# A change to a kernel

A Trainium2 kernel in raw Bass for eight cores. Each change is traced through the code before it is run; then its result is given, and at the end why.

## The inputs

From the reference program:

~~~python
D_MODEL = 1024
BATCH = 8
SEQ = 2048
DEPTH = 1
DEC_BATCH = 128
DEC_SEQ = 8
PAST_LEN = 16384
PAGE_SIZE = 128
D_A = D_MODEL
D_B = D_MODEL
K_A = 3
K_B = 31
PLE_DIM = 256
EPS = 1e-6
LN_EPS = 1e-5
SPLITS = [D_A, 2 * D_A, 3 * D_A, 4 * D_A,
          4 * D_A + D_B, 4 * D_A + 2 * D_B, 4 * D_A + 3 * D_B,
          4 * D_A + 3 * D_B + D_MODEL]
D_IN = 4 * D_A + 3 * D_B + 2 * D_MODEL
kernel_name = "hybrid_shortconv_conformer_conv_decoder_step"
def setup_inputs(seed: int = 0) -> dict:
    key = jax.random.key(seed)
    ks = jax.random.split(key, 24)
    f32 = jnp.float32
    def nrm(k, shape, scale):
        return jax.random.normal(k, shape, f32) * scale
    return {
        "x_prompt": nrm(ks[0], (BATCH, SEQ, D_MODEL), 1.0),
        "x_sample": nrm(ks[1], (DEC_BATCH, DEC_SEQ, D_MODEL), 1.0),
        "state_conv_a": nrm(ks[2], (DEPTH, DEC_BATCH, K_A - 1, D_A), 1.0),
        "state_conv_b": nrm(ks[3], (DEPTH, DEC_BATCH, K_B - 1, D_B), 0.5),
        "p_prompt": nrm(ks[4], (DEPTH, BATCH, SEQ, PLE_DIM), 1.0),
        "p_sample": nrm(ks[5], (DEPTH, DEC_BATCH, DEC_SEQ, PLE_DIM), 1.0),
        "g_mix": 1.0 + nrm(ks[6], (DEPTH, D_MODEL), 0.02),
        "w_in": nrm(ks[7], (DEPTH, D_MODEL, D_IN), D_MODEL ** -0.5),
        "w_conv_a": nrm(ks[8], (DEPTH, K_A, D_A), K_A ** -0.5),
        "w_out_a": nrm(ks[9], (DEPTH, D_A, D_MODEL), D_A ** -0.5),
        "w_conv_b": nrm(ks[10], (DEPTH, K_B, D_B), K_B ** -0.5),
        "b_conv_b": nrm(ks[11], (DEPTH, D_B), 0.02),
        "ln_g": 1.0 + nrm(ks[12], (DEPTH, D_B), 0.02),
        "ln_b": nrm(ks[13], (DEPTH, D_B), 0.02),
        "w_out_b": nrm(ks[14], (DEPTH, D_B, D_MODEL), D_B ** -0.5),
        "w_o": nrm(ks[15], (DEPTH, D_MODEL, D_MODEL), D_MODEL ** -0.5),
        "w_pe": nrm(ks[16], (DEPTH, PLE_DIM, D_MODEL), PLE_DIM ** -0.5),
        "g_ple": 1.0 + nrm(ks[17], (DEPTH, D_MODEL), 0.02),
        "w_pg": nrm(ks[18], (DEPTH, D_MODEL, D_MODEL), D_MODEL ** -0.5),
        "g_final": 1.0 + nrm(ks[19], (D_MODEL,), 0.02),
    }
~~~

## The kernel

This version passes the check below. Parts that the changes do not touch are left out, as marked.

~~~python
import contextlib
import numpy as np
import concourse.bass as bass
import concourse.mybir as mybir
from concourse.bass_utils import run_bass_kernel_spmd
F32 = mybir.dt.float32
BF16 = mybir.dt.bfloat16
AF = mybir.ActivationFunctionType
ALU = mybir.AluOpType
D = 1024
NCH = 8
EPS = 1e-6
LN_EPS = 1e-5
NTOK = 2176
NTB = 1152
V_GMIX, V_GPLE, V_BCONV, V_LNG, V_LNB = 0, 8, 16, 24, 32
V_WCA = 40
NV = 64
BLOCKS = [
    dict(row0=0, t0=0, wb=288, pb=256),
    dict(row0=1152, t0=512, wb=512, pb=512),
]
NP = 512
# ... lines 24 to 35 stand in the diff
NTA = 5
BORDER = [7, 0, 1, 2, 3, 4, 5, 6]
# ... lines 38 to 51 left out
        self.bi, self.row0, self.wb, self.pb = bi, blk["row0"], blk["wb"], blk["pb"]
        self.sw = self.wb - self.pb
        self.U = NP // self.pb
        self.uw = 2 * self.wb
        self.n = self.U * self.wb
        self.N = 2 * self.n
        self.last = bi == len(BLOCKS) - 1
        self.nt = self.N // 128
# ... lines 60 to 62 left out
    def pcols(self, a):
        return a[:, :, 0:self.pb]
    def scols(self, a):
        return a[:, :, self.pb:self.wb]
# ... lines 67 to 82 left out
class Queue:
    def __init__(self, e, sems, tally, done):
        self.e, self.sems, self.tally, self.done, self.seen = e, sems, tally, done, {}
    def wait_ge(self, *steps):
        for step in steps:
            if step is not None:
                sem, n = self.tally.value(step)
                if self.seen.get(sem, 0) < n:
                    self.seen[sem] = n
                    self.e.wait_ge(self.sems[sem], n)
    def inc(self, *steps):
        self.tally.mark(self.done, 1, steps)
        return self.sems[self.done], 1
    def landed(self, sem, *steps):
        self.tally.mark(sem, 16, steps)
        return self.sems[sem], 16
# ... lines 99 to 111 left out
class Steps:
    def __init__(self, q, tally):
# ... lines 114 to 123 stand in the diff
    out_proj = out_res = out_turn = emb = emb_act = emb_act_half = emb_add = final_scale = last_add = last_scale = state_out = nothing
def walk(v):
    left, weights = v.left, v.tally.weights
    blocks = [Block(i) for i in range(len(BLOCKS))]
    count = dict(unit=0, stat=0, pair=0, tmp=0, wdif=0)
    pairs = [0, 1, 2, 3]
    def new(what):
# ... lines 131 to 137 left out
    def emptied(un, *steps):
        left["ps", un[1]] = left["ps", un[1] + 1] = steps
    ring = dict(nl=0, nd=0, done=set())
# ... lines 141 to 146 left out
    def wuse(nm, j, c0=0):
        t = len(v.used)
        v.used.append((nm, c0, j))
        if weights:
            if t >= ring["nl"]:
                pump(NRING)
            assert t < ring["nl"] and weights[t] == (nm, c0, j)
        return t
    def wfree(t, *steps):
        left["ring", t % NRING] = steps
        ring["done"].add(t)
        while ring["nd"] in ring["done"]:
            ring["nd"] += 1
        pump()
# ... lines 161 to 187 left out
    def stat(src, after, half=False, sink=None):
# ... lines 189 to 201 left out
    def do_block(B):
        bi, U, nt, last = B.bi, B.U, B.nt, B.last
        nxt = [] if last else blocks[bi + 1].tiles
        count["tmp"] = count["wdif"] = 0
        ntmp = TW // B.uw
        def talloc():
            return new("tmp") % ntmp
        def tleft(t, *steps):
            left["tmp", t] = steps
        def product8(un, t, u, sis=(0, 1), src="u"):
            for si in sis:
                v.product(B, un, t, src, u, si)
        def proj(t, u, src="u"):
# ... lines 215 to 217 left out
        def halves(t, src, u, un):
            for si in range(2):
                for q in range(2):
# ... lines 221 to 227 stand in the diff
        def mm(un):
            return "mm", un[0], 1
# ... lines 230 to 241 left out
        def glu(j, u, bv, bg):
            t = talloc()
            v.glu(B, j, u, bv, bg, t)
            done = "glu", B.bi, j, u
            tleft(t, done)
# ... lines 247 to 263 stand in the diff
            if j == 0:
                v.square_sum(B, j, p, None)
# ... lines 266 to 274 left out
        def layer_stats():
# ... lines 276 to 344 left out
        def weight_sums(c0, ja, jb):
            ca, cb = c0 if type(c0) is tuple else (c0, c0)
            ta, tb = wuse("in", ja, ca), wuse("in", jb, cb)
            i = new("wdif") % 2
            d = ("wx" if ca != cb else "wd", i)
            v.weight_sums(B, (c0, ja), ta, tb, d)
            gw[c0, ja] = ta, tb, d
        def seven(key, keep, evac, fill, mid, order=(1, 0)):
# ... lines 353 to 386 left out
        def seven_gates(c0, ja, jb, fill, mid):
            ga, gb = tget(c0 == 8 or ja == 7), tget(c0 == 8 or jb == 7)
            key = c0, ja
# ... lines 390 to 399 left out
        def glu_late(j):
            t = wuse("in", j, 5)
            bg = proj(t, 0)
            wfree(t, mm(bg))
            glu(j, 0, held2[j], bg)
# ... lines 405 to 412 stand in the diff
            bh, bc = proj(th, 0), proj(tc, 0)
            short_s(j, 0, bh, bc)
            wfree(th, mm(bh))
# ... lines 416 to 419 left out
            def fill():
# ... lines 421 to 429 left out
            def mid(end):
# ... lines 431 to 472 left out
        tg, tah, ready = {}, {}, {}
# ... lines 474 to 595 left out
        def emb(ti, split=False):
# ... lines 597 to 618 left out
        if bi == 0:
# ... lines 620 to 687 left out
            turn(7, 5)
            half(0, 1, [0])
# ... lines 690 to 697 stand in the diff
            v.glu_out(B, 0)
# ... lines 699 to 704 left out
            v.glu_out(B, 1)
# ... lines 706 to 711 stand in the diff
            v.half_sums(B, 0)
# ... lines 713 to 723 left out
        for j in range(2, NCH):
# ... lines 725 to 734 stand in the diff
            if j < 5:
                v.half_sums(B, (0, 1, 3)[j - 2])
        flush(pend_taps)
        if bi:
            lru = [0, 2, 1, 3]
        else:
            flush(pend_sums)
            conv(6)
            c = count["pair"]
            lru = [pairs[(c + i) % 4] for i in range(4)]
# ... lines 745 to 755 stand in the diff
            tmp_to_pool(left, B, i)
# ... lines 757 to 764 left out
        use_pairs(*o0)
# ... lines 766 to 771 stand in the diff
        use_pairs(1)
# ... lines 773 to 844 left out
        got = out_proj(1)
# ... lines 846 to 875 left out
    for B in blocks:
        do_block(B)
def tmp_to_pool(left, B, i):
    key = "own", (i // 2 if B.U == 2 else i)
    left[key] = left.get(key, ()) + left.get(("tmp", i), ())
def emit(nc, tally):
    def din(name, shape):
        return nc.dram_tensor(name, shape, F32, kind="ExternalInput").ap()
    def dout(name, shape):
        return nc.dram_tensor(name, shape, F32, kind="ExternalOutput").ap()
# ... lines 886 to 897 stand in the diff
    vecs_d = din("vecs", [128, NV])
    gfin_d = din("gfin", [128, D])
    gmix_d = din("gmix", [128, D])
    y_d = dout("y", [NTOK, D])
# ... lines 902 to 912 stand in the diff
        idb = sb("idb", [128, 128], BF16)
        onesf = sb("onesf", [128, 32], F32)
# ... lines 915 to 920 left out
        uT = sb("uT", [128, NCH, NTB], BF16)
        yaT = sb("yaT", [128, NCH, NTB], BF16)
# ... lines 923 to 931 stand in the diff
        pT = regb[:, 2 * D:2 * D + 2 * NTB].rearrange("p (q t) -> p q t", t=NTB)
# ... lines 933 to 943 stand in the diff
        xs = [xsa[:, D * i:D * i + D] for i in range(NXS)]
# ... lines 945 to 954 left out
        pgo = [t[:, 12 * HMAX:12 * HMAX + D] for t in (xsb, mis)]
# ... lines 956 to 958 left out
        tmp = sb("tmp", [128, TW], F32)
# ... lines 960 to 963 left out
        vkeeps = [sb(f"vkeep{i}", [128, 2, 64], F32)[:] for i in range(3)]
        skeep = sb("skeep", [128, NCH, 34], F32)
        ps = st.enter_context(nc.psum_tensor("ps", [128, 8, 512], F32))
        psb = ps.bitcast(BF16)
        sem = {nm: st.enter_context(nc.semaphore(nm)) for nm in SEMAPHORES}
        def pp(B, un):
            return ps[:, un[1]:un[1] + 2, 0:B.wb]
        def tmp_at(B, t):
            return tmp[:, B.uw * t:B.uw * t + B.uw]
# ... lines 973 to 984 left out
        def vcol(off, j=0):
            return vecs[:, off + j:off + j + 1]
# ... lines 987 to 990 left out
        def shifted(rows, w, step, n):
            return bass.AP(tensor=rows.tensor, offset=rows.offset, ap=[[NG * w, 32], [step, 4], [1, n]])
# ... lines 993 to 1016 left out
        class Tensor(Steps):
# ... lines 1018 to 1021 left out
            def turn(self, i, b):
                q = self.q
                q.wait_ge("idb", ("xo", i), *self.left.get(("ps", b), ()))
                for k in range(NCH):
                    mm = q.e.transpose(out=psb[:, b, k * 128:(k + 1) * 128], in_=xo[i % 4][:, k * 128:(k + 1) * 128],
                                       identity=idb[:])
                mm.then_inc(*q.inc(("turned", i)))
            def product(self, B, un, t, src, u, si, part=None):
                q, b = self.q, un[1] + si
                ks = range(NCH) if part is None else range(4 * part, 4 * part + 4)
                c0 = B.uw * u + B.wb * si
# ... lines 1033 to 1036 left out
                if src == "u":
                    q.wait_ge(*[("uT", B.bi, i) for i in range(c0 // 128, (c0 + B.wb + 127) // 128)])
                for k in ks:
                    if src != "u":
                        q.wait_ge((src, B.bi, k, u if src == "ya" else B.U - 1))
                    mm = q.e.matmul(ps[:, b, 0:B.wb], lhsT=ring[t % NRING][:, 128 * k:128 * k + 128],
                                    rhs=of[:, k, c0:c0 + B.wb], start=(k == 0), stop=(k == NCH - 1))
# ... lines 1044 to 1061 stand in the diff
                                                start=(st == 0), stop=(st == 1),
                                                tile_position=(0, 32 * cg), skip_group_check=True)
                    mm.then_inc(*q.inc(("cvr", bi, j, i), *([("cv", bi, j)] if i == len(parts) - 1 else [])))
            def layer_stats(self, B, un, lt):
                q, w = self.q, B.N // 4
                for i, (src, nm) in enumerate(((accs, "accs"), (accq, "accq"))):
                    q.wait_ge("onesf", (nm, B.bi, 7, 0), (nm, B.bi, 7, 1), *self.left.get(("ps", un[1] + i), ()))
# ... lines 1069 to 1073 left out
            def seven(self, B, at, p, b, wsrc, usrc, s, first):
                q, bi, wb = self.q, B.bi, B.wb
                c0 = wb * s
# ... lines 1077 to 1144 left out
        class Scalar(Steps):
            def begin(self):
# ... lines 1147 to 1150 left out
            def stat(self, k, src, after, half, sink):
                q = self.q
                of = {"x0": x0, "xs": xsh, "A": Abuf, "B": Bbuf}[src[0]][src[1]]
                to = junk if sink is None else xn[sink]
                q.wait_ge(*after, *(self.left.get("junk", ()) if sink is None else ()))
                if sink is not None:
                    q.wait_ge(*self.left.get(("us", 0), ()))
                q.e.activation(out=h2(to), in_=of, func=AF.Square, accum_out=ssq[:, k:k + 1]).then_inc(*q.inc(("sq", k)))
            def scale_x0(self, i, k, act):
# ... lines 1160 to 1164 left out
            def glu(self, B, j, u, bv, bg, t):
                q = self.q
# ... lines 1167 to 1193 stand in the diff
                if j == 0:
                    q.wait_ge(*self.left.get("accq", ()))
# ... lines 1196 to 1198 left out
                to = tmp_at(B, t) if type(t) is int else tile(B, t)
                q.wait_ge(*self.left.get(("tmp", t) if type(t) is int else t[0:2], ()))
                q.e.activation(out=to[:, 0:B.n], in_=cbuf[:, j, r0:r0 + B.n], func=AF.Square) \
                    .then_inc(*q.inc(("cc", B.bi, j, p)))
            def layer_stats(self, B, un, lt):
                q, w, bi = self.q, B.N // 4, B.bi
                t = tile(B, lt)
                tm, tv, ts = t[:, 0:w], t[:, w:2 * w], t[:, 2 * w:4 * w]
# ... lines 1207 to 1306 left out
        class Vector(Steps):
# ... lines 1308 to 1316 left out
            def scale_x0(self, i, k, act):
# ... lines 1318 to 1324 left out
            def turn(self, i, b):
                q = self.q
                q.wait_ge("vecs", ("turned", i))
                q.e.tensor_tensor(out=uT[:, :, 128 * i:128 * i + 128],
                                  in0=psb[:, b, :].rearrange("p (k t) -> p k t", t=128),
                                  in1=vecs[:, V_GMIX:V_GMIX + 8].unsqueeze(2).to_broadcast([128, NCH, 128]),
                                  op=ALU.mult).then_inc(*q.inc(("uT", 0, i)))
            def glu(self, B, j, u, bv, bg, t):
                q, gj, v = self.q, 8 * B.bi + j, j % 2
                tg, pv, keep = B.two(tmp_at(B, t)), pp(B, bv), vkeeps[j % 3]
                q.wait_ge(("mm", bv[0], 1), ("glu.t", B.bi, j, u))
# ... lines 1336 to 1344 stand in the diff
                                               op0=ALU.add, op1=ALU.mult)
# ... lines 1346 to 1354 stand in the diff
                if B.last:
                    one = q.e.scalar_tensor_tensor(
# ... lines 1357 to 1378 stand in the diff
                if j == 0:
                    return
# ... lines 1381 to 1384 left out
                q.e.tensor_tensor(out=accs[:, cols], in0=cbuf[:, 0, cols] if j == 1 else accs[:, cols],
                                  in1=cbuf[:, j, cols], op=ALU.add).then_inc(*q.inc(("accs", bi, j, p)))
# ... lines 1387 to 1389 left out
            def layer_stats(self, B, un, lt):
# ... lines 1391 to 1395 left out
            def short_s(self, B, j, u, bh, bc, t):
# ... lines 1397 to 1401 left out
                one = q.e.tensor_tensor(out=B.rows(sext[:, :, 1:1 + NPOS], u), in0=B.split(pc), in1=B.split(th), op=ALU.mult)
# ... lines 1403 to 1433 left out
            def branch_z(self, B, j, u, bz, bb, t):
                q, tz = self.q, B.two(tmp_at(B, t))
                q.wait_ge(("mm", bb[0], 1), ("zs", B.bi, j, u))
                q.e.tensor_tensor(out=tz, in0=pp(B, bb), in1=tz, op=ALU.mult).then_inc(*q.inc(("z", B.bi, j, u)))
            def half_sums(self, B, k):
# ... lines 1439 to 1442 left out
                q.wait_ge(*[("uT", B.bi, i) for i in range(B.nt)], *self.left.get(("us", 1 - B.bi), ()))
# ... lines 1444 to 1446 left out
            def weight_sums(self, B, key, ta, tb, d):
                q = self.q
                name = "gw", B.bi, *key
                d0, d1, d2 = dif[d[0]][d[1]]
# ... lines 1451 to 1457 stand in the diff
                q.e.tensor_tensor(out=W[:, 0:512], in0=W[:, 512:D], in1=W[:, 0:512], op=ALU.subtract) \
                    .then_inc(*q.inc((*name, 2)))
                q.wait_ge((*name, 1))
                q.e.tensor_tensor(out=d2, in0=A[:, 512:D], in1=d1, op=ALU.subtract).then_inc(*q.inc((*name, 3)))
            def seven_plus(self, B, at, n, to, b, kp):
                q, wb = self.q, B.wb
# ... lines 1464 to 1534 left out
            def last_add(self, B, ti, be, c):
                q, Bt, At = self.q, Bbuf[ti % 2], Abuf[ti % 2]
                for h in range(2):
# ... lines 1538 to 1541 left out
                    q.e.scalar_tensor_tensor(out=Bt[:, h], in0=Bt[:, h], scalar=0.5, in1=At[:, h],
                                             op0=ALU.mult, op1=ALU.add).then_inc(*q.inc(("E", B.bi, ti, h)))
            def last_scale(self, B, ti, c):
                q, Bt = self.q, Bbuf[ti % 2]
                q.wait_ge(("E", B.bi, ti, 1), ("sq", c + 1))
                q.e.tensor_tensor(out=Bt[:, 1], in0=Bt[:, 1], in1=gfin[:, 512:1024], op=ALU.mult).then_inc(*q.inc(("lg", 1)))
                q.wait_ge(("lr",))
                q.e.scalar_tensor_tensor(out=Bt[:, 0], in0=Bt[:, 0], scalar=rsd[:, c:c + 1], in1=gfin[:, 0:512],
                                         op0=ALU.mult, op1=ALU.mult).then_inc(*q.inc(("lg", 0)))
        class Pool(Steps):
            def identity(self):
                q = self.q
                q.wait_ge("onesf")
                q.e.affine_select(out=idb[:], in_=onesf[:, 0:1].to_broadcast([128, 128]), pattern=[[1, 128]], compare_op=ALU.is_equal, fill=0.0,
                                  base=0, channel_multiplier=-1).then_inc(*q.inc("idb"))
# ... lines 1557 to 1563 stand in the diff
                q, f = self.q, 4.0 if half else 1.0
                q.wait_ge(("sq", k))
                q.e.tensor_scalar(out=msq[:, k:k + 1], in0=ssq[:, k:k + 1], scalar1=f / D, scalar2=f * EPS,
                                  op0=ALU.mult, op1=ALU.add).then_inc(*q.inc(("msq", k)))
# ... lines 1568 to 1588 stand in the diff
                q.wait_ge(("ln.m", B.bi), ("ln.r", B.bi))
                q.e.tensor_tensor(out=t[:, 3 * w:4 * w], in0=t[:, 0:w], in1=t[:, 2 * w:3 * w], op=ALU.mult) \
                    .then_inc(*q.inc(("ln.x", B.bi)))
            def short_in(self, B, j):
                q = self.q
                q.wait_ge(("keep", 0, j) if B.bi else "halo", *self.left.get("sext", ()))
                one = q.e.tensor_copy(out=sext[:, 6:8, 0:1], in_=halo_s[:, j, :].unsqueeze(2))
                if B.sw:
                    q.wait_ge("hista")
                    one = q.e.tensor_copy(out=sexts[:, 0:32], in_=hista[:, j, :])
                one.then_inc(*q.inc(("sx", B.bi, j)))
            def short_keep(self, B, j):
                q = self.q
                sk = skeep[:, j, :].rearrange("p (s w) -> p s w", s=2)
                to = sk[:, :, 0:1] if B.last else halo_s[:, j, :].unsqueeze(2)
                q.wait_ge(("s", B.bi, j, B.U - 1), ("sx", B.bi, j))
                one = q.e.tensor_copy(out=to, in_=sext[:, 6:8, NPOS:NPOS + 1])
                if B.sw:
                    one = q.e.tensor_copy(out=sk[:, :, 1:17], in_=sexts[:, 128:160].rearrange("p (s w) -> p s w", s=2))
                one.then_inc(*q.inc(("keep", B.bi, j)))
            def last_weight(self, B, nm, k):
                q = self.q
                to, src = {"wo": (wo_t, w_o), "wpe": (wpe_t, w_pe)}[nm]
# ... lines 1612 to 1632 left out
        class Sync(Steps):
            def x0_in(self, i):
                q = self.q
                sem_ = f"x0_{i}" if i < NXS + 4 else "xs0"
                q.e.dma_start(out=x0[i], in_=h2(x_d[128 * i:128 * i + 128, :])).then_inc(*q.landed(sem_, ("x0", i)))
            def begin(self):
# ... lines 1639 to 1642 left out
                q.e.dma_start(out=hista[:], in_=sa_d).then_inc(*q.landed("hista", "hista"))
            def load_x0(self, i):
                self.q.wait_ge(("sq", 0), ("xo", 0))
                self.x0_in(i)
            def load_x(self, u, slot, row):
                q = self.q
                q.wait_ge(*self.left.get(("xs", slot), ()))
# ... lines 1650 to 1678 stand in the diff
                q.wait_ge(("ln.x", bi))
                q.e.dma_start(out=lnd[bi].rearrange("q (g w) -> g q w", g=4),
                              in_=tile(B, lt)[0:128:32, 2 * w:4 * w].rearrange("p (q w) -> p q w", q=2)) \
                    .then_inc(*q.landed("lnw", ("lnw", bi)))
                q.wait_ge(("lnw", bi))
                for u in range(B.U):
                    for i, dst in enumerate((accs, accq)):
                        q.e.dma_start(out=B.rng(dst, u),
                                      in_=lnd[bi][i:i + 1, B.uw * u:B.uw * u + B.uw].to_broadcast([128, B.uw])) \
                            .then_inc(*q.landed(f"ln{i}{u}", ("ln", bi, u, i)))
# ... lines 1689 to 1710 left out
            def load_gmix(self, B, gm):
                q = self.q
                q.wait_ge(*self.left.get(gm[0:2], ()))
                q.e.dma_start(out=tile(B, gm)[:, 0:D], in_=gmix_d).then_inc(*q.landed("gmix", "gmix"))
            def transpose_next(self, B, what, ti, to):
                q, i = self.q, ti % 2
                if what == "uT":
                    q.wait_ge(("xn", ti))
                    q.e.dma_start_transpose(out=uT[:, :, 128 * ti:128 * ti + 128], in_=xn[i]) \
                        .then_inc(*q.landed(f"tr{i}", ("uT", 1, ti)))
                else:
                    q.wait_ge(("xb", B.bi, ti, 1), *self.left.get(("u2", i), ()))
                    q.e.dma_start_transpose(out=u2Ts[i][:], in_=xb[i]).then_inc(*q.landed(f"u2{i}", ("u2T", B.bi, ti)))
            def final_scale(self, B, ti, k):
                q, row0 = self.q, B.tiles[ti]
                q.wait_ge(("D", B.bi, ti))
                q.e.dma_start(out=h2(y_d[row0:row0 + 128, :]), in_=Bbuf[ti % 2]) \
# ... lines 1728 to 1734 stand in the diff
                q.e.dma_start(out=sk_d, in_=skeep[:]).then_inc(*q.landed("sk", "sk"))
            def last_scale(self, B, ti, c):
                q, row0 = self.q, B.tiles[ti]
                q.wait_ge(("lg", 0))
                q.e.dma_start(out=y_d[row0:row0 + 128, 0:512], in_=Bbuf[ti % 2][:, 0]).then_inc(*q.landed("yl0", ("yl", 0)))
            def end(self):
                n0, n1 = ntiles
                self.q.wait_ge(("yl", 0), ("yl", 1), "sk", "hist", *[("ko", 8 + j) for j in range(5, 8)],
# ... lines 1743 to 1757 left out
        def _(e):
            sp = Sync(Queue(e, sem, tally, "sp_done"), tally)
            walk(sp)
            sp.end()
# ... lines 1762 to 1768 stand in the diff
           g_mix, w_in, w_conv_a, w_out_a, w_conv_b, b_conv_b, ln_g, ln_b,
           w_out_b, w_o, w_pe, g_ple, w_pg, g_final):
# ... lines 1771 to 1786 left out
    cv = np.zeros((2, NCH, 8, 4, 4, NG, 8, 4), np.float32)
    for st, sh, pi, po in np.ndindex(2, 4, 8, 8):
# ... lines 1789 to 1792 left out
    cv = cv.reshape(2, NCH, 128, D)
    def tiled(w):
        w = f(w)
        n = w.shape[1] // 128
        return np.ascontiguousarray(w.reshape(8, 128, n, 128).transpose(2, 1, 0, 3)).reshape(n, 128, D)
    gfin, gmix = [np.ascontiguousarray(np.broadcast_to(f(g)[None, :], (128, D)))
                        for g in (g_final, g_mix[0])]
    gord = (128 * np.arange(8)[:, None] + np.arange(128).reshape(NG, 4).T.reshape(1, 128)).reshape(D)
    cols = np.arange(9 * D)
# ... lines 1802 to 1808 stand in the diff
    in_maps = []
    for c in range(NC):
# ... lines 1811 to 1815 left out
        m["pT"] = np.ascontiguousarray(np.concatenate([p_prompt[0, c], ps_], axis=0)[rows].T).reshape(2, 128, NTOK)
        sa = state_conv_a[0, s0:s0 + 16]
# ... lines 1818 to 1824 stand in the diff
    res = run_bass_kernel_spmd(_CACHE["nc"], in_maps, core_ids=list(range(NC)))
    R = res.results
# ... lines 1827 to 1830 left out
    def sk(c):
        return R[c]["sk"].transpose(1, 0, 2).reshape(D, 2, 17)
    nca_p = np.stack([sk(c)[:, :, 0].T for c in range(NC)], axis=0)[None]
# ... lines 1834 to 1840 stand in the diff
    out = (y_prompt, y_sample, nca_p, ncb_p, nca_s, ncb_s)
    return tuple(np.ascontiguousarray(o, dtype=np.float32) for o in out)
~~~

## The check

Each version is built for the chip and then run in the instruction-level simulator with its race detector on. The run must end, and the outputs must be finite and agree with the reference within bounds. A version can fail by a data race, a semaphore race, a deadlock, NaN or inf, wrong values, a read of memory that it has not written, or a refusal by the build. The simulator fills memory that was never written with NaN and refuses most reads of bytes that still belong to an earlier tile. The race detector takes semaphore waits and drains, with what follows from them, as order. Queue order serves between TensorE's matmuls and transposes, except in the row-tile case below; on another engine it does not order a compute instruction's write after an earlier compute instruction's read, whatever the distance. It also counts as data races, when nothing orders them, two engines on one PSUM bank and 32-partition quadrant, reads included; two matmuls from different row tiles of one tiling mode into one bank and quadrant; and two Pool instructions in which different Q7 cores both read or both write the same 16 partitions, the cores being counted from each operand's start partition. A wait on an engine's compute instruction covers its earlier compute instructions. Most reads of SBUF or PSUM bytes last written under another tensor's name are refused, padding included.

## Change 1, to the kernel above

~~~diff
--- before.py
+++ after.py
@@ -24,12 +24,11 @@
 NPOS = 128
 HV = 4
 WP = HV + NPOS
-WS = 5 * 16
 NG = 32
 NRING = 14
 NXS = 4
 TW = 6 * D
-RP, RS = NG * WP, NG * WS
+RP, RS = NG * WP, 2 * NG * 16
 SEXT0 = 6 * D
 HMAX = NTB // 2
 XT0 = 2 * HMAX
@@ -114,10 +113,10 @@
         self.q, self.tally, self.left, self.used = q, tally, {}, []
     def nothing(self, *a, **k):
         pass
-    begin = identity = load_x0 = fill = stat = scale_x0 = turn = load_weight = load_x = sample_hist = nothing
+    begin = identity = load_x0 = fill = stat = scale_x0 = turn = load_weight = load_cw = zero_cw = load_x = sample_hist = nothing
     last_weight = gate_weight_in = gate_weight_scale = gate_weight_load = nothing
     scale_next = transpose_next = load_gmix = load_gfin = load_p = carry_state = drain = nothing
-    product = glu = glu_out = conv = conv_out = square_sum = layer_stats = layer_spread = nothing
+    product = glu = glu_out = conv = conv_out = conv_bias = square_sum = layer_stats = layer_spread = nothing
     short_in = short_s = short_tap0 = short_taps = short_gate = short_keep = branch_z = nothing
     half_sums = weight_sums = seven = seven_copy = seven_plus = seven_gate = seven_silu = seven_mul = nothing
     norm = norm_silu = silu_z = yb_mul = gate_tanh = merge = merge_sum = nothing
@@ -221,7 +220,7 @@
                     v.product(B, un, t, src, u, si, q)
                     if (si, q) != (1, 1):
                         yield
-        pend_taps, pend_sums, pend_fin = [], [], []
+        pend_taps, pend_sums, pend_fin, pend_bias = [], [], [], []
         def flush(work):
             while work:
                 work.pop(0)()
@@ -247,17 +246,23 @@
             emptied(bv, done)
             emptied(bg, ("glu.t", B.bi, j, u))
         def conv(j):
-            t = wuse("cv", j), wuse("cw", j)
+            t = wuse("cv", j)
             parts = [palloc()] + ([palloc()] if B.sw else [])
             v.conv(B, j, t, parts)
-            for ti in t:
-                wfree(ti, ("cv", bi, j))
-            ts = talloc() if B.sw else None
-            v.conv_out(B, j, parts, ts)
+            wfree(t, ("cv", bi, j))
+            if j + 2 < NCH:
+                v.load_cw(B, j + 2)
+            ts, tm = talloc() if B.sw else None, []
+            while j == NCH - 1 and len(tm) < U:
+                tm = [t for t in tm if t != ntmp - 1] + [talloc()]
+            v.conv_out(B, j, parts, tm, ts)
             for i, un in enumerate(parts):
-                emptied(un, ("ca", bi, j, i))
+                emptied(un, ("ta", bi, j, i))
+            for t in tm:
+                tleft(t, ("tb", bi, j, 0))
             if B.sw:
-                tleft(ts, ("tb", bi, j, 1))
+                tleft(ts, ("c", bi, j))
+            pend_bias.append(lambda: v.conv_bias(B, j, ts))
             for p in range(2):
                 pend_sums.append(lambda *a, p=p: square_sum(j, p, *a))
         def square_sum(j, p, take=None):
@@ -405,8 +410,8 @@
             v.glu_out(B, j)
         def short_pair(j, filler):
             flush(pend_taps)
+            weight_sums((3, 0), j, j)
             flush(pend_sums)
-            weight_sums((3, 0), j, j)
             v.short_in(B, j)
             use_pairs(1 if j > 1 else 0, 3)
             th, tc = wuse("in", j, 2), wuse("in", j, 1)
@@ -690,8 +695,10 @@
             turn(8, 7)
             half(0, 1, [1])
             pump(NRING)
-            v.sample_hist(0)
-            v.sample_hist(1)
+            for j in range(2):
+                v.zero_cw(B, j, ())
+                v.load_cw(B, j)
+                v.sample_hist(j)
             half(3, 0)
             first_free(0)
             first_glu(0, 1)
@@ -706,6 +713,9 @@
             count["pair"] = 0
         else:
             use_pairs(3, 0, 1, 2)
+            for j in range(2):
+                v.zero_cw(B, j, [left["u2", (blocks[0].nt - 1) % 2][0]])
+                v.load_cw(B, j)
             for j in range(4, NCH):
                 left["c", j] = (("y", 0, blocks[0].nt - (1 if j < 6 else 2)),)
             glu_proj(0)
@@ -725,10 +735,12 @@
             if bi:
                 use_pairs(0)
                 glu_late(j)
+                flush(pend_bias)
                 short_pair(j, value(j + 1) if j < NCH - 1 else gate_gen(0))
                 continue
             conv(j - 2)
             glu_proj(j)
+            flush(pend_bias)
             short_chunk(j)
             if j + 1 < NCH:
                 v.sample_hist(j + 1)
@@ -745,11 +757,14 @@
         use_pairs(*lru)
         if not bi:
             gate_plain(0)
-        flush(pend_sums)
+            flush(pend_bias)
+            flush(pend_sums)
         gate_plain(1)
+        flush(pend_bias)
         if not bi:
             v.half_sums(B, 2)
         weight_sums(7, 2, 3)
+        flush(pend_sums)
         use_pairs(*(lru[0:2] if U == 2 else lru[2:3]))
         conv(7)
         for i in range(ntmp):
@@ -766,6 +781,7 @@
         touch(*o0)
         queue(("a", 0))
         rest()
+        flush(pend_bias)
         mids = [lambda f=f: f(tget) for f in pend_sums]
         pend_sums.clear()
         gates("a", 7, 2, 3, ("a", 1), mids=mids)
@@ -886,12 +902,12 @@
     x_d = din("x", [NTOK, D])
     pT_d = din("pT", [2, 128, NTOK])
     sa_d = din("sa", [128, NCH, 32])
-    sb_d = din("sb", [D, 512])
+    sb_d = din("sb", [NCH, 128, RS])
     w_in = din("w_in", [9 * NCH, 128, D])
     w_oa = din("w_oa", [NCH, 128, D])
     w_ob = din("w_ob", [NCH, 128, D])
     w_cv = din("w_cv", [NCH, 128, D])
-    w_cw = din("w_cw", [NCH, 128, D])
+    w_cw = din("w_cw", [NCH, 32, D])
     w_o = din("w_o", [D, D])
     w_pg = din("w_pg", [D, D])
     w_pe = din("w_pe", [256, D])
@@ -902,11 +918,11 @@
     vk_d = dout("vk", [D, 2, 16])
     vs_d = dout("vs", [D, 2, 64])
     sk_d = dout("sk", [128, NCH, 34])
-    hist_d = dout("hist", [D, 512])
+    hist_d = dout("hist", [D, RS // 2])
     vd = [nc.dram_tensor(f"vd{i}", [NCH, 8, 128, WP], BF16).ap() for i in range(2)]
     lnd = [nc.dram_tensor(f"lnd{i}", [2, Block(i).N], F32).ap() for i in range(2)]
     wpgd = nc.dram_tensor("wpgd", [NCH, 128, D], BF16).ap()
-    vsd = nc.dram_tensor("vsd", [NCH, 8, 128, WS], BF16).ap()
+    vsd = nc.dram_tensor("vsd", [NCH, 128, RS], BF16).ap()
     with contextlib.ExitStack() as st:
         def sb(name, shape, dt):
             return st.enter_context(nc.sbuf_tensor("t_" + name, shape, dt))
@@ -923,9 +939,10 @@
         cbuf = sb("cbuf", [128, NCH, NTB], F32)
         cbufb = cbuf.bitcast(BF16)
         ring = [sb(f"ring{i}", [128, D], BF16) for i in range(NRING)]
-        reg = sb("reg", [128, RP + RS], F32)
+        reg = sb("reg", [128, ((NCH + 2) * D + 2 * NTB) // 2], F32)
         regb = reg.bitcast(BF16)
         R = [regb[:, RP * i:RP * (i + 1)] for i in range(2)]
+        cw = [regb[:, 2 * (RP + RS) + D * i:2 * (RP + RS) + D * (i + 1)] for i in range(2)]
         Rs = [regb[:, 2 * RP + RS * i:2 * RP + RS * (i + 1)] for i in range(2)]
         wpg_t = regb[:, 2 * D + 2 * NTB:(NCH + 2) * D + 2 * NTB].rearrange("p (k m) -> p k m", m=D)
         wpe_t = regb[:, 0:2 * D].rearrange("p (k m) -> p k m", m=D)
@@ -933,11 +950,11 @@
         wo_t = cbufb[:, :, NTB:NTB + D]
         AB = [cbuf[:, 2 * i:2 * i + 2, 0:512] for i in range(4)]
         Abuf, Bbuf = AB[0:2], AB[2:4]
-        vta = sb("vt", [128, 2 * 8 * (WP + WS)], BF16)
+        vta = sb("vt", [128, 2 * 1536], BF16)
         vtf = [vta[:, 8 * WP * i:8 * WP * (i + 1)].rearrange("p (s w) -> p s w", s=8) for i in range(2)]
         vt = [t[:, :, HV:WP] for t in vtf]
-        vts = [vta[:, 16 * WP + 8 * WS * i:16 * WP + 8 * WS * (i + 1)] for i in range(2)]
-        vth, vtn = [[t[:, a:b].rearrange("p (s w) -> p s w", s=8) for t in vts] for a, b in ((0, 512), (512, 640))]
+        vtn = [vta[:, 16 * WP + 128 * i:16 * WP + 128 * (i + 1)] for i in range(2)]
+        halo_v = sb("halo_v", [128, NCH, 8, HV], BF16)
         sexts = sb("sexts", [128, 160], F32)[:]
         xsa = sb("xs", [128, NXS * D], F32)
         xsb = xsa.bitcast(BF16)
@@ -1044,18 +1061,18 @@
                 if ks[-1] == NCH - 1:
                     mm.then_inc(*q.inc(("mm", un[0], si)))
             def conv(self, B, j, t, parts):
-                q, bi, w_ = self.q, B.bi, [ring[i % NRING] for i in t]
-                q.wait_ge(("w", t[0]), ("w", t[1]), ("R", bi, j))
+                q, bi, w_ = self.q, B.bi, [ring[t % NRING], cw[j % 2]]
+                q.wait_ge(("w", t), ("cw", bi, j), ("R", bi, j))
                 for i, un in enumerate(parts):
                     if i:
                         q.wait_ge(("Rs", bi, j))
                     q.wait_ge(*self.left.get(("ps", un[1]), ()), *self.left.get(("ps", un[1] + 1), ()))
-                    src, wr, first, n = ((R[j % 2], WP, HV, NPOS), (Rs[j % 2], WS, 16, 16))[i]
+                    src, n = ((R[j % 2], NPOS), (Rs[j % 2], 16))[i]
                     for k in range(8):
                         for st in range(2):
                             for cg in range(4):
                                 g = 8 * cg + k
-                                c0 = wr * g + (0, first)[i] + (0 if i else first) - st * (16 if i else 1)
+                                c0 = RS // 2 * st + 16 * g if i else WP * g + HV - st
                                 o = ps[32 * cg:32 * cg + 32, un[1], 32 * k:32 * k + n] if i else \
                                     ps[32 * cg:32 * cg + 32, un[1] + k // 4, n * (k % 4):n * (k % 4) + n]
                                 mm = q.e.matmul(o, lhsT=w_[st][:, 32 * g:32 * g + 32], rhs=src[:, c0:c0 + n],
@@ -1167,27 +1184,18 @@
                 q.wait_ge(("mm", bg[0], 1), *self.left.get(("tmp", t), ()))
                 q.e.activation(out=B.two(tmp_at(B, t)), in_=pp(B, bg), func=AF.Tanh, scale=0.5) \
                     .then_inc(*q.inc(("glu.t", B.bi, j, u)))
-            def conv_out(self, B, j, parts, ts):
-                q = self.q
-                for i, un in enumerate(parts):
-                    q.wait_ge(("tb", B.bi, j, i))
-                    c = cbuf[:, j, 0:B.N].rearrange("p (s n) -> p s n", s=2 * B.U)
-                    end = [("c", B.bi, j)] if i == len(parts) - 1 else []
-                    if i == 0:
-                        for u in range(2):
-                            src = ps[:, un[1]:un[1] + 2, :].rearrange("p b (x a l) -> p a (b x) l", a=8, l=32)
-                            to = c[:, B.U * u:B.U * u + B.U, 0:B.pb].rearrange("p s (a x l) -> p s a x l", x=4, l=32)
-                            for h in range(B.U):
-                                na = 4 // B.U
-                                a0 = 4 * u + na * h
-                                q.e.activation(out=to[:, h], in_=src[:, a0:a0 + na], func=AF.Identity, scale=0.5,
-                                               bias=vcol(V_BCONV, j)) \
-                                    .then_inc(*q.inc(*([("ca", B.bi, j, 0), *end] if (u, h) == (1, B.U - 1) else [])))
-                    else:
-                        src = ps[:, un[1], 0:256].rearrange("p (s a l) -> p s a l", s=4, l=32)[:, :, :, 0:16]
-                        to = c[:, :, B.pb:B.wb].rearrange("p s (a l) -> p s a l", l=16)
-                        q.e.activation(out=to, in_=src, func=AF.Identity, scale=0.5, bias=vcol(V_BCONV, j)) \
-                            .then_inc(*q.inc(("ca", B.bi, j, 1), *end))
+            def conv_bias(self, B, j, ts):
+                q = self.q
+                c = cbuf[:, j, 0:B.N].rearrange("p (s n) -> p s n", s=2 * B.U)
+                q.wait_ge(("tb", B.bi, j, 0))
+                q.e.activation(out=B.pcols(c), in_=B.pcols(c), func=AF.Identity, scale=0.5, bias=vcol(V_BCONV, j)) \
+                    .then_inc(*q.inc(*([] if B.sw else [("c", B.bi, j)])))
+                if B.sw:
+                    q.wait_ge(("tb", B.bi, j, 1))
+                    src = tmp_at(B, ts)[:, 256:512].rearrange("p (s a l) -> p s a l", s=4, l=32)[:, :, :, 0:16]
+                    to = B.scols(c).rearrange("p s (a l) -> p s a l", l=16)
+                    q.e.activation(out=to, in_=src, func=AF.Identity, scale=1.0, bias=vcol(V_BCONV, j)) \
+                        .then_inc(*q.inc(("c", B.bi, j)))
             def square_sum(self, B, j, p, t):
                 q, r0 = self.q, B.n * p
                 q.wait_ge(("c", B.bi, j))
@@ -1336,9 +1344,7 @@
                 if gj >= 2:
                     q.wait_ge(("vd", gj - 2))
                     if gj - 2 < NCH:
-                        q.wait_ge(("vdh", gj - 2))
-                    if B.sw:
-                        q.wait_ge(("vsd", gj - 2))
+                        q.wait_ge(("vh", gj - 2))
                 if B.bi:
                     q.wait_ge(*self.left.get(("wd", j % 2), ()))
                 one = q.e.scalar_tensor_tensor(out=B.rows(vt[v], u), in0=B.split(tg), scalar=1.0, in1=B.split(pv),
@@ -1346,9 +1352,6 @@
                 if gj >= 3:
                     q.wait_ge(("ko", gj - (3 if j >= 3 else (2, 2, 5)[j])))
                 if B.sw:
-                    q.e.scalar_tensor_tensor(
-                        out=vts[v][:, 512 + 64 * u:576 + 64 * u].rearrange("p (s n) -> p s n", s=2), in0=B.scols(tg), scalar=1.0,
-                        in1=B.scols(pv), op0=ALU.add, op1=ALU.mult)
                     one = q.e.scalar_tensor_tensor(
                         out=keep[:, u, :].rearrange("p (s n) -> p s n", s=2), in0=B.scols(tg), scalar=1.0,
                         in1=B.scols(pv), op0=ALU.add, op1=ALU.mult)
@@ -1357,22 +1360,32 @@
                         out=keep[:, :, 0:16].rearrange("p s (a n) -> p s a n", n=4), in0=B.split(tg)[:, :, :, NPOS - 4:],
                         scalar=1.0, in1=B.split(pv)[:, :, :, NPOS - 4:], op0=ALU.add, op1=ALU.mult)
                 one.then_inc(*q.inc(("glu", B.bi, j, u)))
-            def conv_out(self, B, j, parts, ts):
+            def conv_out(self, B, j, parts, tm, ts):
                 q, bi = self.q, B.bi
-                sides = []
-                for i, un in enumerate(parts):
-                    if i == 0:
-                        got, mid = ps[:, un[1]:un[1] + 2, :], cbuf[:, j, 0:1024]
-                        q.wait_ge(("cvr", bi, j, 0), *self.left.get(("c", j), ()))
+                mid = [tmp[:, B.uw * tm[0]:B.uw * tm[0] + 1024] if tm else cbuf[:, j + 1, 0:1024]]
+                q.wait_ge(("cvr", bi, j, 0), *self.left.get(("c", j), ()))
+                for key in [("tmp", t) for t in tm] or [("c", j + 1)]:
+                    q.wait_ge(*self.left.get(key, ()))
+                q.e.transpose(out=mid[0], in_=ps[:, parts[0][1]:parts[0][1] + 2, :]).then_inc(*q.inc(("ta", bi, j, 0)))
+                if B.sw:
+                    mid.append(tmp_at(B, ts)[:, 0:256])
+                    q.wait_ge(("cvr", bi, j, 1), *self.left.get(("tmp", ts), ()))
+                    q.e.transpose(out=mid[1], in_=ps[:, parts[1][1], 0:256]).then_inc(*q.inc(("ta", bi, j, 1)))
+                c = B.pcols(cbuf[:, j, 0:B.N].rearrange("p (s n) -> p s n", s=2 * B.U))
+                q.wait_ge(("ta", bi, j, 0))
+                for a in range(B.U):
+                    if B.U == 2:
+                        src = mid[0].rearrange("p (k x s a c) -> p a (x s) k c", k=8, x=4, a=2, c=4)[:, a]
+                        to = c[:, :, NPOS * a:NPOS * a + NPOS].rearrange("p s (x l) -> p x s l", x=4)
                     else:
-                        got, mid = ps[:, un[1], 0:256], tmp_at(B, ts)[:, 0:256]
-                        q.wait_ge(("cvr", bi, j, 1), *self.left.get(("tmp", ts), ()))
-                    sides.append((got, mid))
-                    q.e.transpose(out=mid, in_=got).then_inc(*q.inc(("ta", bi, j, i)))
-                for i, (got, mid) in enumerate(sides):
-                    q.wait_ge(("ta", bi, j, i))
-                    q.e.transpose(out=got, in_=mid.rearrange("p (k x c) -> p x k c", k=8, c=4)) \
-                        .then_inc(*q.inc(("tb", bi, j, i)))
+                        src = mid[0].rearrange("p (k x c) -> p x k c", k=8, c=4)
+                        to = cbuf[:, j, 0:B.N].rearrange("p (h x l) -> p x h l", x=4, l=32)
+                    one = q.e.transpose(out=to, in_=src)
+                one.then_inc(*q.inc(("tb", bi, j, 0)))
+                if B.sw:
+                    q.wait_ge(("ta", bi, j, 1))
+                    q.e.transpose(out=tmp_at(B, ts)[:, 256:512], in_=mid[1].rearrange("p (k x c) -> p x k c", k=8, c=4)) \
+                        .then_inc(*q.inc(("tb", bi, j, 1)))
             def square_sum(self, B, j, p, t):
                 q, bi = self.q, B.bi
                 cols = slice(B.n * p, B.n * p + B.n)
@@ -1451,7 +1464,7 @@
                 A, W = ring[ta % NRING], ring[tb % NRING]
                 q.wait_ge(("w", ta), ("w", tb), *self.left.get(d, ()))
                 if d[0] == "wd":
-                    q.wait_ge(*[("vd", 8 * B.bi + i) for i in (6, 7)], *[("vdh", i) for i in (6, 7) if not B.bi])
+                    q.wait_ge(*[("vd", 8 * B.bi + i) for i in (6, 7)], *[(nm, i) for nm in ("vh", "vsd") for i in (6, 7) if not B.bi])
                 q.e.tensor_tensor(out=d0, in0=W[:, 0:512], in1=A[:, 0:512], op=ALU.subtract).then_inc(*q.inc((*name, 0)))
                 q.wait_ge((*name, 0))
                 q.e.tensor_tensor(out=d1, in0=W[:, 512:D], in1=d0, op=ALU.subtract).then_inc(*q.inc((*name, 1)))
@@ -1557,7 +1570,7 @@
             def load_weight(self, t, key):
                 q, k = self.q, t % NRING
                 nm, c0, j = key
-                src = w_in[c0 * NCH + j, :, :] if nm == "in" else {"oa": w_oa, "ob": w_ob, "cv": w_cv, "cw": w_cw}[nm][j, :, :]
+                src = w_in[c0 * NCH + j, :, :] if nm == "in" else {"oa": w_oa, "ob": w_ob, "cv": w_cv}[nm][j, :, :]
                 q.wait_ge(*self.left.get(("ring", k), ()))
                 q.e.dma_start(out=ring[k][:, :], in_=src).then_inc(*q.landed(f"ring{k}", ("w", t)))
             def stat(self, k, src, after, half, sink):
@@ -1568,21 +1581,34 @@
                 q.wait_ge("mhalf", ("msq", k))
                 q.e.tensor_tensor(out=rsd[:, k:k + 1], in0=msq[:, k:k + 1], in1=mhalf[:, 0:1], op=ALU.pow) \
                     .then_inc(*q.inc(("rsd", k)))
+            def zero_cw(self, B, j, after):
+                q = self.q
+                q.wait_ge(*after)
+                q.e.memset(cw[j], 0.0).then_inc(*q.inc(("cwz", B.bi, j)))
+            def load_cw(self, B, j):
+                q = self.q
+                q.wait_ge(*[("cv", B.bi, j - 2) if j >= 2 else ("cwz", B.bi, j)])
+                q.e.dma_start(out=cw[j % 2][0:128:4, :], in_=w_cw[j]).then_inc(*q.landed(f"cw{j % 2}", ("cw", B.bi, j)))
             def sample_hist(self, j):
                 q = self.q
                 if j >= 2:
                     q.wait_ge(("vsd", j - 2))
-                q.e.dma_start(out=vts[j % 2][:, 0:512], in_=sb_d[128 * j:128 * j + 128, :]) \
-                    .then_inc(*q.landed(f"vts{j % 2}", ("vtsh", j)))
+                q.e.dma_start(out=vsd[j], in_=sb_d[j]).then_inc(*q.landed(f"vts{j % 2}", ("vtsh", j)))
             def glu_out(self, B, j):
                 q, gj = self.q, 8 * B.bi + j
-                keep, hist = vkeeps[j % 3][:, :, 0:64 if B.sw else 16], vts[j % 2][:, 0:512]
+                keep, v = vkeeps[j % 3][:, :, 0:64 if B.sw else 16], j % 2
+                if B.bi:
+                    q.wait_ge(("vd", gj - 2), ("vh", j), *self.left.get(("wd", 0), ()), *self.left.get(("wd", 1), ()))
+                    q.e.tensor_copy(out=vtf[v][:, :, 0:HV], in_=halo_v[:, j]).then_inc(*q.inc(("vh", gj)))
                 q.wait_ge(("glu", B.bi, j, B.U - 1))
+                if not B.bi:
+                    q.e.tensor_copy(out=halo_v[:, j], in_=vt[v][:, :, NPOS - HV:]).then_inc(*q.inc(("vh", gj)))
                 q.e.tensor_scalar(out=keep, in0=keep, scalar1=0.5, scalar2=None, op0=ALU.mult).then_inc(*q.inc(("vk", gj)))
                 if B.sw:
-                    q.wait_ge(("vtsh", j))
-                    q.e.tensor_scalar(out=hist, in0=hist, scalar1=2.0, scalar2=None, op0=ALU.mult) \
-                        .then_inc(*q.inc(("vt2", j)))
+                    q.wait_ge(("vk", gj))
+                    if j >= 2:
+                        q.wait_ge(("vsd", j - 2))
+                    q.e.tensor_copy(out=vtn[v], in_=vkeeps[j % 3].rearrange("p s n -> p (s n)")).then_inc(*q.inc(("vn", j)))
             def layer_stats(self, B, un, lt):
                 q, w = self.q, B.N // 4
                 t = tile(B, lt)
@@ -1650,29 +1676,24 @@
                 q.e.dma_start(out=xs[slot], in_=x_d[row:row + 128, :]).then_inc(*q.landed(f"xs{slot}", ("x", u)))
             def glu_out(self, B, j):
                 q, bi, v = self.q, B.bi, j % 2
-                gj, h0 = 8 * bi + j, HV if bi else 0
-                q.wait_ge(("vtz", v), ("glu", bi, j, B.U - 1))
-                q.e.dma_start(out=vd[bi][j, :, :, h0:].rearrange("s p w -> p s w"), in_=vtf[v][:, :, h0:]) \
-                    .then_inc(*q.landed(f"vd{v}", ("vd", gj)))
-                if not B.last:
-                    q.e.dma_start(out=vd[bi + 1][j, :, :, 0:HV].rearrange("s p w -> p s w"), in_=vt[v][:, :, NPOS - HV:]) \
-                        .then_inc(*q.landed(f"vdh{v}", ("vdh", gj)))
+                gj = 8 * bi + j
+                q.wait_ge(("vh", gj) if bi else ("vtz", v), ("glu", bi, j, B.U - 1))
+                q.e.dma_start(out=vd[bi][j].rearrange("s p w -> p s w"), in_=vtf[v]).then_inc(*q.landed(f"vd{v}", ("vd", gj)))
                 if B.sw:
-                    q.wait_ge(("vt2", j))
-                    for (a, b), part in (((0, 64), vth[v]), ((64, 80), vtn[v])):
-                        q.e.dma_start(out=vsd[j, :, :, a:b].rearrange("s p w -> p s w"), in_=part) \
-                            .then_inc(*q.landed(f"vsd{v}", *([("vsd", gj)] if a else [])))
+                    q.wait_ge(("vn", j), ("vtsh", j))
+                    new = vsd[j].rearrange("(a b s) (h g n) -> s h b g a n", a=8, b=4, h=2, n=16)[3, 0]
+                    for c4 in range(4):
+                        q.e.dma_start(out=new[c4], in_=vtn[v][32 * c4:32 * c4 + 32, :].rearrange("p (s n) -> p s n", s=8)) \
+                            .then_inc(*q.landed(f"vsd{v}", *([("vsd", gj)] if c4 == 3 else [])))
                 q.wait_ge(("vk", gj))
                 q.e.dma_start(out=(vs_d if B.sw else vk_d)[128 * j:128 * j + 128, :, :],
                               in_=vkeeps[j % 3][:, :, 0:64 if B.sw else 16]).then_inc(*q.landed(f"vk{j % 3}", ("ko", gj)))
                 q.wait_ge(("vd", gj), *self.left.get(("R", v), ()))
-                if bi:
-                    q.wait_ge(("vdh", j))
                 q.e.dma_start(out=R[v][:, HV - 1:RP], in_=shifted(vd[bi][j], WP, 1, RP - HV + 1)) \
                     .then_inc(*q.landed(f"R{v}", ("R", bi, j)))
                 if B.sw:
                     q.wait_ge(("vsd", gj))
-                    q.e.dma_start(out=Rs[v][:, 0:RS - 48], in_=shifted(vsd[j], WS, 16, RS - 48)) \
+                    q.e.dma_start(out=Rs[v], in_=vsd[j]) \
                         .then_inc(*q.landed(f"Rs{v}", ("Rs", bi, j)))
             def layer_spread(self, B, lt):
                 q, w, bi = self.q, B.N // 4, B.bi
@@ -1728,7 +1749,7 @@
                     .then_inc(*q.landed(f"y{ti % 2}", ("y", B.bi, ti)))
             def carry_state(self):
                 q = self.q
-                q.e.dma_start(out=hist_d, in_=sb_d).then_inc(*q.landed("hist", "hist"))
+                q.e.dma_start(out=hist_d.rearrange("(j p) n -> j p n", p=128), in_=sb_d[:, :, 0:RS // 2]).then_inc(*q.landed("hist", "hist"))
             def state_out(self):
                 q = self.q
                 q.wait_ge(("keep", 0, 7), ("keep", 1, 7))
@@ -1762,7 +1783,7 @@
 SEMAPHORES = ["pe_done", "act_done", "dve_done", "pool_done", "vecs", "hista", "lnw", "gfin", "gmix", "pT", "sk",
               "hist"] + [f"ring{i}" for i in range(NRING)] + [f"xs{i}" for i in range(NXS)] + \
     [f"{nm}{i}" for nm in ("x0_", "wo", "wpg") for i in range(8)] + [f"vk{i}" for i in range(3)] + \
-    [f"{nm}{i}" for nm in ("vts", "wpe", "pgs", "pgo", "ln0", "ln1", "vd", "vdh", "vsd", "R", "Rs", "tr", "u2", "y", "yl")
+    [f"{nm}{i}" for nm in ("vts", "cw", "wpe", "pgs", "pgo", "ln0", "ln1", "vd", "vsd", "R", "Rs", "tr", "u2", "y", "yl")
      for i in range(2)]
 _CACHE = {}
 def kernel(x_prompt, x_sample, state_conv_a, state_conv_b, p_prompt, p_sample,
@@ -1802,7 +1823,7 @@
     for q in (4, 5):
         cols[q * D:q * D + D] = q * D + gord
     ginv = np.argsort(gord)
-    shared = dict(w_in=tiled(w_in[0][:, cols]), w_oa=tiled(w_out_a[0]), w_ob=tiled(w_out_b[0]), w_cv=cv[0], w_cw=cv[1],
+    shared = dict(w_in=tiled(w_in[0][:, cols]), w_oa=tiled(w_out_a[0]), w_ob=tiled(w_out_b[0]), w_cv=cv[0], w_cw=np.ascontiguousarray(cv[1].reshape(NCH, 32, 4, D)[:, :, 0]),
                   w_o=f(w_o[0]), w_pg=f(w_pg[0]), w_pe=f(w_pe[0]), vecs=vecs, gfin=gfin, gmix=gmix)
     rows = token_rows()
     inv = np.argsort(rows)
@@ -1818,7 +1839,11 @@
         m["sa"] = np.ascontiguousarray(sa.transpose(2, 1, 0).reshape(8, 128, 32).transpose(1, 0, 2))
         sb_ = np.zeros((16, 32, D), np.float32)
         sb_[:, 2:] = state_conv_b[0, s0:s0 + 16]
-        m["sb"] = np.ascontiguousarray(sb_.reshape(16, 4, 8, D).transpose(3, 2, 1, 0)[gord]).reshape(D, 512)
+        hv = sb_.reshape(16, 4, 8, D).transpose(3, 2, 1, 0)[gord].reshape(NCH, 4, NG, 8, 4, 16).transpose(0, 3, 1, 4, 2, 5)
+        hs = np.zeros((NCH, 8, 4, 4, 2, NG, 16), np.float32)
+        hs[:, :, :, :, 0] = hv[:, :, :, [1, 2, 3, 0]]
+        hs[:, :, :, 0, 1] = hv[:, :, :, 0]
+        m["sb"] = hs.reshape(NCH, 128, RS)
         in_maps.append(m)
     if "nc" not in _CACHE:
         _CACHE["nc"] = build_program()
@@ -1834,7 +1859,8 @@
     nca_s = np.concatenate([sk(c)[:, :, 1:].transpose(2, 1, 0) for c in range(NC)], axis=0)[None]
     ncb_p = np.stack([R[c]["vk"][ginv].reshape(D, 8, 4).transpose(2, 1, 0).reshape(32, D)[2:] for c in range(NC)], axis=0)[None]
     def nb(c):
-        h = R[c]["hist"][ginv].reshape(D, 8, 4, 16).transpose(3, 2, 1, 0).reshape(16, 32, D)[:, 10:]
+        h = R[c]["hist"].reshape(NCH, 8, 4, 4, NG, 16)[:, :, :, [3, 0, 1, 2]].transpose(0, 2, 4, 1, 3, 5)
+        h = h.reshape(D, 8, 4, 16)[ginv].transpose(3, 2, 1, 0).reshape(16, 32, D)[:, 10:]
         v = R[c]["vs"][ginv].reshape(D, 8, 16).transpose(2, 1, 0)
         return np.concatenate([h, v], axis=1)
     ncb_s = np.concatenate([nb(c) for c in range(NC)], axis=0)[None]
~~~

### Trace

1. Diff in order.
 - Constants: `RS` 2560→1024.
 - Steps: new `load_cw`, `zero_cw`, `conv_bias`.
 - `conv`: only `cv` stays in the ring; `cw` moves to a two-slot resident buffer; `tm` tiles and `pend_bias` are new.
 - `short_pair`: `weight_sums` moves ahead of the sums.
 - Start of both blocks: `zero_cw`/`load_cw`. Loop and tail: `flush(pend_bias)`.
 - DRAM: `sb`, `w_cw`, `hist`, `vsd` change shape. SBUF: `reg`, `vt` shrink; `cw`, `halo_v`, `vtn` appear.
 - Tensor `conv` indices; Scalar `conv_out` becomes `conv_bias`; Vector `glu`, `conv_out`, `weight_sums`; Pool `zero_cw`, `load_cw`, `sample_hist`, `glu_out`; Sync `glu_out`, `carry_state`; semaphores; host layouts.

2. Space and bounds. `reg` is (10·1024+2304)/2 = 6272 F32, or 12544 bf16. `cw[1]` ends at 2·(4224+1024)+2048 = 12544, exactly the end. `wpg_t` also ends at 2048+2304+8192 = 12544. `vta` is 3072; `vtn[1]` ends at 2112+256 = 2368. The total shrinks by more than the 512 bytes of `halo_v`.

3. Are all bytes of `cw` written before a matmul reads them? `memset(cw[j], 0.0)` fills 128 partitions and marks `cwz`; `load_cw` waits on it, then writes 32 partitions at `0:128:4`. For j>=2 it waits ("cv", bi, j-2), the last reader of that slot. Conv waits ("cw", bi, j). The load casts F32 to bf16 from Pool, which the Trainium skill (DMA page) gives as SWDGE's job. Each slot has its own semaphore, and load j+2 follows a conv that waited for load j. Closed.

4. `cw` overlaps `wpg_t` rows 6 and 7 (4352+6·1024 = 10496). Block 1's memset waits `left["u2", (9-1)%2][0]`, that is, slot 0's last user in block 0. That step's definition and the body of `gate_weight_load` are left out. In block 0 the same rows formerly overlapped `Rs[0]` and `Rs[1]` (8448 to 13568), which conv 7 read. In block 1 no `Rs` is written, so whether rows 6 and 7 are reloaded there after conv 7 is decided by unseen lines. This remains a residual risk.

5. Sample history layout. Old `Rs` partition (a, b, step), column 80g+x, held `vsd[a, 32b+g, x+16·step]`. Tap st=0 began at 16, giving time blocks 1, 2, 3, new; tap st=1 began at 0, with only step 0 kept by the weight. New `hs` half 0 is `hv[..., [1,2,3,0]]`, with step 3 overwritten by `new[c4]`; half 1 holds block 0 at step 0 and zeros elsewhere. `c0 = 512*st + 16*g`; the last read is 512+496+16 = 1024. Output `hist` stores half 0, and `[3,0,1,2]` restores order 0..3. Consistent.

6. Scaling. Formerly history was doubled and everything took scale 0.5. Now history is not doubled, `vtn` copies `keep` after its multiplication by 0.5, and the sample bias uses `scale=1.0`; prompt stays at 0.5. The copy waits ("vk", gj). Closed.

7. DRAM order on `vsd[j]`. Pool writes all of it (`vtsh`); Sync waits ("vn", j) and ("vtsh", j), then sends four DMAs totalling 64 on `vsd{v}`; the `Rs` load waits the last mark, value 64 the first time. DMA queues give these accesses no order, but these waits do. Reuse of `vtn[v]` waits ("vsd", j-2).

8. `vkeeps` gains a reader, the `vn` copy. Vector's rewrite at gj=3 waits ("ko", 0). Sync issues that DMA after waiting ("vn", 0), so the read is covered. In block 1, gj=8, 9, 10 wait ko 6, 7, 5, whose slots are 0, 1, 2. Closed.

9. Halo. In block 0 Pool copies the tail of `vt[v]` into `halo_v[:, j]` and marks `vh`; Vector's rewrite waits ("vh", gj-2). In block 1 Pool waits ("vd", gj-2), ("vh", j) and both `wd` slots, then writes columns 0:4; Sync waits ("vh", gj) before sending the whole `vtf[v]`. Vector writes columns 4 onward, so there is no overlap. `weight_sums` over `vta` waits vd 6, 7, vh 6, 7 and vsd 6, 7 in block 0, and vd 14, 15 in block 1. The removed `vdh` waits are thus replaced.

10. Conv output, block 0, U=2. First transpose: PSUM to `cbuf[:, j+1, 0:1024]`. Second: column index xx = 8x+2s+a, written at 288s+128a+32x. The old copy took a8 = 2s+a and (b, x) = xx//8 to the same place. U=1: h=8, target 128h+32x, the same as the old 512u+128a+32x. Values match.

11. Is `cbuf[:, j+1]` free as scratch? conv(3) in block 1 uses row 4 and waits `left["c", 4]`, the y DMA. conv(0) writes rows 0 and 1, both in Abuf[0], after ("cvr", 1, 0, 0), which follows all block-0 matmuls on TensorE. conv(j) then overwrites row j, read by conv(j-1)'s second transpose; Vector's wait on ("ta", bi, j, 0) covers that earlier instruction. Scalar's sample columns follow `tb` of the same j. Closed.

12. conv(7) has no row 8, so it uses `tmp`. Block 0: uw=576, ntmp=10; two consecutive tiles give 1152 ≥ 1024, and tile 9 is dropped if it comes first. Block 1: one tile of 1024. Waits cover both keys, and `tb` releases them.

13. Could deferred bias stall its consumers? `square_sum` waits ("c", bi, j), marked by Scalar itself, so bias must precede it. Block 0: conv(j-2), glu_proj, `flush(pend_bias)`, then `short_chunk`. conv(6): gate_plain(0), bias, sums. conv(7): `rest()`, bias, then mids. In block 1 the bias flush precedes `short_pair`'s sums. In block 0, `ts` of conv(7) is released only by ("c", 0, 7) and passes to "own" before the flush; whether `queue` or `rest` takes that tile earlier lies in left-out lines.

14. `load_cw` on Pool waits for cv j, whose inputs all come earlier in the walk, so no cycle shows. Conv's PSUM pairs are freed by `ta`, after Vector's last read; Scalar no longer touches them.

15. No printed line yields a fault. The riskiest new access is `cw` sharing bytes with `wpg_t`, closed on entry by the wait on `left["u2", ...]`, with its reload unseen. The forecast is a pass.

Verdict before the run: it passes the check (chance of passing: 73 in 100).

### Result

The version passed the check. It also gave the right result on a Trainium2 chip.

## Why change 1 passed

A near version failed with a semaphore race:

~~~text
SemaphoreRace: Pool (I-10095) increments semaphore 157:vts0 from 16 to 32 and is not ordered after SP (I-10810)'s wait for it >= 16, which can be met by Pool (I-10061) (incremented it to 16) and also by this update: on hardware the wait may pass after either.
~~~

From that version to this one:

~~~diff
--- before.py
+++ after.py
@@ -1592,4 +1592,6 @@
             def sample_hist(self, j):
                 q = self.q
+                if j >= 2:
+                    q.wait_ge(("vsd", j - 2))
                 q.e.dma_start(out=vsd[j], in_=sb_d[j]).then_inc(*q.landed(f"vts{j % 2}", ("vtsh", j)))
             def glu_out(self, B, j):
~~~

The place that could most easily have broken is `sample_hist`. Its DMA now writes DRAM `vsd[j]`, a different row for every j, so the retained wait ("vsd", j - 2) no longer protects a buffer. It still orders the shared semaphore `vts{j % 2}`.

Sync's `glu_out` waits ("vn", j) and ("vtsh", j), then issues the four `new` DMAs, the last of which marks ("vsd", gj). When Pool has seen ("vsd", j - 2), Sync has therefore passed its wait on vtsh j-2, and Pool's next 16 on that semaphore comes after it.

The near version lacks exactly these two lines. Its message names `vts0` going from 16 to 32 on Pool while SP's wait for >= 16 can be met by either update: the DMAs for j = 2 and j = 0, the second and the first on that semaphore. The other `vsd` wait on Pool stands in `glu_out`, and for j = 2 it orders the `vtn` copy there, not this DMA.

The deciding rule is in the message. The Trainium skill (DMA page) adds that two DMAs in flight on one semaphore can fill the count before the first has landed. Here Sync's `new` blocks could then be overwritten by late history; that outcome is not run.

The trace in hindsight. The forecast was right. Two steps hold false details that change nothing in the verdict. Step 1 says that `hist` changes shape and that `vtn` appears, but `RS // 2` is 512, so `hist` stays [1024, 512] with only its layout changed, and `vtn` already existed as a view of `vta`. Step 4 says that conv 7 read `Rs[0]` and `Rs[1]`, but `Rs[j % 2]` gives it `Rs[1]` alone. The main risk, however, was passed over: step 7 says "Sync waits ("vn", j) and ("vtsh", j)" but does not ask whether Pool's DMA for j+2 could raise the same `vts` semaphore before that wait. Step 3 does make that test for `cw`, where ("cv", B.bi, j - 2) orders the next load.

Step 4 (the `wpg_t` reload), step 13 (`ts` passing to "own") and, in part, step 11 (block-0 readers of Abuf) rest on left-out lines. The result settles them as far as the check and that chip run reach. Step 15 names the `cw`/`wpg_t` overlap as riskiest; the near version's run bears on `vts` instead.

To carry over. When a DMA's destination moves from a reused buffer to separate DRAM rows but its semaphore is still shared by alternate trips, check that the next increment stays ordered after the earlier wait or after the increments which that wait counted.
